# A change to a kernel

A Trainium2 kernel in raw Bass. Each change is traced through the code before it is run; then its result is given, and at the end why.

## The inputs

From the reference program:

~~~python
D_MODEL = 1024
BATCH = 1
SEQ = 512
DEPTH = 1
DEC_BATCH = 8
DEC_SEQ = 8
PAST_LEN = 2048
PAGE_SIZE = 128
MLA_HEADS = 8
MLA_Q_RANK = 256
MLA_KV_RANK = 128
MLA_NOPE = 64
MLA_ROPE = 32
MLA_V = 64
DSA_HEADS = 8
DSA_KV_HEADS = 2
DSA_HEAD_DIM = 64
IDX_HEADS = 8
IDX_DIM = 64
DSA_TOPK_MAX = 256
MIX_WIDTH = MLA_HEADS * MLA_V + DSA_HEADS * DSA_HEAD_DIM
IN_SPLITS = (MLA_Q_RANK, MLA_KV_RANK, MLA_ROPE, DSA_HEADS * DSA_HEAD_DIM, DSA_KV_HEADS * DSA_HEAD_DIM,
             DSA_KV_HEADS * DSA_HEAD_DIM, IDX_HEADS * IDX_DIM, IDX_HEADS, IDX_DIM)
IN_WIDTH = sum(IN_SPLITS)
N_MEM = 256
X_HEADS = 4
X_HEAD_DIM = 64
PEER_HEADS = 8
PEER_N_KEYS = 128
PEER_N_EXPERTS = PEER_N_KEYS * PEER_N_KEYS
PEER_KEY_DIM = 256
PEER_TOPK = 16
PEER_TOKEN_BLOCK = 256
ROPE_THETA = 10000.0
NORM_EPS = 1e-6
Q_BLOCK = 128
kernel_name = 'mla_dsa_peer_hybrid_step'
~~~

The reference program's inputs, by name, type and shape:

~~~text
x_prompt: float32 [1, 512, 1024]
x_sample: float32 [8, 8, 1024]
cache_mla_ckv: float32 [1, 160, 128, 128]
cache_mla_kr: float32 [1, 160, 128, 32]
cache_dsa_kv: float32 [1, 160, 128, 2, 2, 64]
cache_dsa_idx: float32 [1, 160, 128, 64]
cache_mem_k: float32 [1, 8, 256, 4, 64]
cache_mem_v: float32 [1, 8, 256, 4, 64]
page_table: int32 [8, 16]
mem_prompt: float32 [1, 256, 1024]
norm_mix: float32 [1, 1024]
w_in: float32 [1, 1024, 1768]
mla_q_norm: float32 [1, 256]
w_uq: float32 [1, 256, 768]
mla_kv_norm: float32 [1, 128]
w_uk: float32 [1, 128, 8, 64]
w_uv: float32 [1, 128, 8, 64]
w_o: float32 [1, 1024, 1024]
norm_mem: float32 [1, 1024]
mem_norm: float32 [1, 1024]
wq_x: float32 [1, 1024, 256]
wk_x: float32 [1, 1024, 256]
wv_x: float32 [1, 1024, 256]
wo_x: float32 [1, 256, 1024]
norm_ffn: float32 [1, 1024]
w_pq: float32 [1, 1024, 2048]
peer_keys: float32 [1, 8, 2, 128, 128]
peer_u: float32 [1, 16384, 1024]
peer_v: float32 [1, 16384, 1024]
norm_final: float32 [1024]
~~~

## The kernel

This version passes the check below. Parts that the changes do not touch are left out, as marked.

~~~python
from contextlib import ExitStack
import numpy as np
import concourse.bass as bass
from concourse import mybir
from concourse.alu_op_type import AluOpType as ALU
F32 = mybir.dt.float32
F32R = mybir.dt.float32r
BF16 = mybir.dt.bfloat16
U32 = mybir.dt.uint32
I32 = mybir.dt.int32
ACT = mybir.ActivationFunctionType
AX = mybir.AxisListType.X
P = 128
D = 1024
KD = D // P
SEQ, NB, NQ = 512, 8, 8
NS = NB * NQ
NTOK = SEQ + NS
# ... lines 19 to 31 left out
NKEY, PH, PK = 128, 8, 16
BANK = 512
C_ID, C_IOTA, C_CAUSAL, C_NEW, C_SAME, C_COS, C_SIN = 0, 128, 256, 384, 448, 960, 1280
C_ALL = 1600
def rows(t):
    return P if t < NBLK - 1 else NS
def toks(t):
    return slice(t * P, t * P + rows(t))
def block_a(nc, T, h, sems):
    ctx = ExitStack()
    with ctx:
        def sb(name, shape, dt=F32):
            return ctx.enter_context(nc.sbuf_tensor(name, shape, dt))
        def sem(name):
            return sems.enter_context(nc.semaphore(name))
        PS = ctx.enter_context(nc.psum_tensor("psA", [P, 8 * BANK], F32))
        def bank(b, n=BANK, at=0, p0=0, p1=P):
            return PS[p0:p1, b * BANK + at:b * BANK + at + n]
# ... lines 50 to 137 left out
        S = {n: sem(n) for n in names}
# ... lines 139 to 144 left out
        def keys_of(u):
            kind, t, i = u
# ... lines 147 to 151 left out
        NORM = {"mix": (0, 5, 0), "mem": (5, 2, 2 * KD), "xmem": (7, 5, KD)}
# ... lines 153 to 159 left out
        block = ctx.enter_context(nc.Block())
        @block.sync
        def _(sp):
# ... lines 163 to 167 left out
            sp.dma_start(gkv[:], T["mla_kv_norm"].broadcast_to([P, P])).then_inc(S["gk_in"], 16)
# ... lines 169 to 171 left out
            for dst, name in ((w_uqn, "w_uqn"), (w_uqr, "w_uqr"), (w_ukT, "w_ukT"), (w_uv, "w_uv")):
                sp.dma_start(dst, T[name]).then_inc(S["wsm_in"], 16)
            for t in range(NBLK):
# ... lines 175 to 178 left out
                for name, c, n in (("ckv", CKV, 128), ("kr", KR, 32), ("kv", DK, 256), ("idx", IK, 64)):
                    dst = T[f"new_{name}_p"][toks(t), :] if t < 4 else T[f"new_{name}_s"]
                    sp.dma_start(dst, proj[0:R, t, c:c + n]).then_inc(S["out_st"], 16)
# ... lines 182 to 232 left out
        def _(pool):
            pool.memset(st[:, 156:158], -0.5).then_inc(S["half_ready"], 1)
            pool.memset(bdq[:], 0.0).then_inc(S["c16"], 1)
            def norm_rstd(stage):
                base, n, _ = NORM[stage]
                for t in range(n):
                    u, R = base + t, nrows(stage, t)
                    pool.wait_ge(S["sq_done"], u + 1)
                    nc.gpsimd.tensor_scalar(st[0:R, 40 + u:41 + u], st[0:R, u:u + 1], 1.0 / D, EPS,
                                            ALU.mult, ALU.add).then_inc(S["ms_done"], 1)
                    pool.wait_ge(S["ms_done"], u + 1)
                    nc.gpsimd.tensor_tensor(st[0:R, 80 + u:81 + u], st[0:R, 40 + u:41 + u],
                                            st[0:R, 156:157], ALU.pow).then_inc(S["rstd_done"], 1)
            pool.wait_ge(S["half_ready"], 1)
            norm_rstd("mix")
            pool.wait_ge(S["cst_in"], 16)
            for t in range(NBLK):
                R = rows(t)
                pool.wait_ge(S["sq2_done"], t + 1)
                for j, n in ((0, 256), (1, 128)):
                    c = 120 + 2 * t + j
                    nc.gpsimd.tensor_scalar(st[0:R, c:c + 1], st[0:R, c:c + 1], 1.0 / n, EPS,
                                            ALU.mult, ALU.add).then_inc(S["ms2_done"], 1)
                pool.wait_ge(S["ms2_done"], 2 * t + 2)
                nc.gpsimd.tensor_tensor(st[0:R, 140 + 2 * t:142 + 2 * t], st[0:R, 120 + 2 * t:122 + 2 * t],
                                        st[0:R, 156:158], ALU.pow).then_inc(S["rstd2_done"], 1)
                pool.wait_ge(S["rp_dve"], t + 1)
                if t >= 1:
                    pool.wait_ge(S["tA_mm"], 2 * t - 1)
                nc.gpsimd.tensor_copy(kk[0:R, 0:128].rearrange("p (a c) -> p a c", a=4),
                                      proj[0:R, t, KR:KR + 32].unsqueeze(1).broadcast_to([R, 4, 32]))\
                    .then_inc(S["ioA"], 1)
                nc.gpsimd.tensor_copy(kk[0:R, 128:256].rearrange("p (a c) -> p a c", a=2),
                                      proj[0:R, t, IK:IK + 64].unsqueeze(1).broadcast_to([R, 2, 64]))\
                    .then_inc(S["rp_pool"], 1)
            norm_rstd("mem")
            norm_rstd("xmem")
        @block.scalar
        def _(act):
            def norm_scale(stage):
                base, n, _ = NORM[stage]
# ... lines 274 to 320 left out
            for p in range(4):
                act.wait_ge(S["up_mm"], p + 1)
                nc.scalar.activation(qnT[:, p, :], bank(2 * (p % 2), NTOK), ACT.Copy).then_inc(S["up_ev"], 1)
            for t in range(4):
                act.wait_ge(S["vm_mm"], t + 1)
                nc.scalar.activation(Vm[:, t, :], bank(6 + t % 2), ACT.Copy).then_inc(S["vm_ev"], 1)
# ... lines 327 to 341 left out
            def probs_out(i, u):
# ... lines 343 to 346 left out
                nc.scalar.activation(PT[:, i % 2, 0:L], bank(2 + i % 2, L), ACT.Copy).then_inc(S["at_PT"], 1)
# ... lines 348 to 361 left out
            for i in range(NB):
                p, kind = divmod(i, 2)
# ... lines 364 to 383 left out
            for c in range(2):
                act.wait_ge(S["qx_mm"], c + 1)
                nc.scalar.activation(qxT[:, c, :], bank(2 + 2 * c, NTOK), ACT.Copy).then_inc(S["qx_ev"], 1)
            attention(n_self, n_self + n_cross)
        @block.vector
        def _(dve):
# ... lines 390 to 407 left out
            def rope(eng_sem, R, t, x, out, nh, half):
                n = nh * 2 * half
                step = 32 // half
# ... lines 411 to 413 left out
                A = ropeA[0:R, 0:n].rearrange("p (h a c) -> p h a c", h=nh, a=2)
# ... lines 415 to 425 left out
            for t in range(NBLK):
# ... lines 427 to 444 left out
                V.scalar_tensor_tensor(out=proj[0:R, t, CKV:CKV + 128], in0=proj[0:R, t, CKV:CKV + 128],
                                       scalar=st[0:R, 141 + 2 * t:142 + 2 * t], in1=gkv[0:R, :],
                                       op0=ALU.mult, op1=ALU.mult).then_inc(S["ckv_done"], 1)
                dve.wait_ge(S["tB_mm"], 2 * t + 1)
                gain = gcol[:, 4 * KD:4 * KD + 2].unsqueeze(2).broadcast_to([P, 2, R])
                V.tensor_tensor(cqT[:, :, toks(t)], bank(7, 2 * R).rearrange("p (a r) -> p a r", a=2), gain,
                                ALU.mult).then_inc(S["tB_ev"], 1)
# ... lines 452 to 490 left out
            for i in range(24):
# ... lines 492 to 496 left out
                if hd == 0:
                    V.tensor_scalar(acc, relu[:, i % 2, 0:L], iw, None, ALU.mult).then_inc(S["ix_acc"], 1)
                else:
                    dve.wait_ge(S["ix_acc"], i)
                    V.scalar_tensor_tensor(out=acc, in0=relu[:, i % 2, 0:L], scalar=iw, in1=acc,
                                           op0=ALU.mult, op1=ALU.add).then_inc(S["ix_acc"], 1)
            taken = [0]
            def top_k(x, m, k):
                base = taken[0]
                with dve.Fori(0, k // 8) as r:
                    V.max(m, x).then_inc(S["tk"], 1)
                    dve.wait_ge(S["tk"], base + 2 * r + 1)
                    dve.nop(nofuse=True)
                    V.match_replace(x, m, x, TAKEN).then_inc(S["tk"], 1)
                    dve.wait_ge(S["tk"], base + 2 * r + 2)
                    dve.nop(nofuse=True)
                taken[0] += 2 * (k // 8)
            for t in range(1, 4):
# ... lines 515 to 517 left out
                V.tensor_tensor(acc[:, L - P:L], acc[:, L - P:L], causal, ALU.add).then_inc(S["tk"], 1)
                taken[0] += 1
                dve.wait_ge(S["tk"], taken[0])
# ... lines 521 to 541 left out
            def heads_out(i, u):
                kind, t, hd = u
# ... lines 544 to 571 left out
            V.tensor_tensor(selE, same.rearrange("p (b h t) -> p b h t", b=NB, h=8),
                            proj[0:NS, 4, IW:IW + 8].unsqueeze(1).unsqueeze(3).broadcast_to([NS, NB, 8, NQ]),
                            ALU.mult).then_inc(S["sel_E"], 1)
# ... lines 575 to 583 left out
            V.tensor_scalar(mbs, sw, -2e38, NEG, ALU.is_ge, ALU.mult).then_inc(S["mbs_done"], 1)
# ... lines 585 to 597 left out
            for i in range(NB):
                p, kind = divmod(i, 2)
# ... lines 600 to 602 left out
                V.tensor_scalar(ssm[:, 1, i:i + 1], ssm[:, 0, i:i + 1], -(MLA_SCALE, DSA_SCALE)[kind],
                                None, ALU.mult).then_inc(S["ss_nb"], 1)
# ... lines 605 to 620 left out
            for i in range(2 * NBLK):
# ... lines 622 to 625 left out
                V.tensor_tensor(hs, bank(2 + i % 2, p1=R), hs, ALU.add).then_inc(S["h_done"], 1)
# ... lines 627 to 640 left out
            for i in range(2 * NBLK):
# ... lines 642 to 645 left out
                V.tensor_tensor(hs, bank(i % 2, p1=R), hs, ALU.add).then_inc(S["hx_done"], 1)
            dve.wait_ge(S["hx_done"], 2 * NBLK)
        @block.tensor
        def _(pe):
            M = nc.tensor.matmul
            TR = nc.tensor.transpose
            def norm_transpose(stage):
                base, n, _ = NORM[stage]
# ... lines 654 to 665 left out
            pe.wait_ge(S["win_in"], 16 * KD)
# ... lines 667 to 755 left out
            for t in range(4):
                if t >= 2:
                    pe.wait_ge(S["vm_ev"], t - 1)
                M(bank(6 + t % 2), kT[:, 0, toks(t)], w_uv, start=True, stop=True).then_inc(S["vm_mm"], 1)
# ... lines 760 to 766 left out
            def scores(i, u):
                kind, t, hd = u
# ... lines 769 to 804 left out
            def values(i, u):
                kind, t, hd = u
# ... lines 807 to 853 left out
            def head_sum(i):
# ... lines 855 to 857 left out
                M(bank(kc, n, p1=NS), Dp[:, p, :], relus[:, i % 2, 0:n], start=(p == 0), stop=(p == 3),
                  skip_group_check=True).then_inc(S["xi_sc"], 1)
# ... lines 860 to 878 left out
            def pair_scores(i):
                p, kind = divmod(i, 2)
# ... lines 881 to 888 left out
                for b2 in range(2):
                    b = 2 * p + b2
                    for kc in range(5):
# ... lines 892 to 907 left out
                        else:
# ... lines 909 to 916 left out
                            last = M(out, same16[:, b, :], mbs[:, kc * 512:kc * 512 + n], start=False, stop=True,
                                     skip_group_check=True)
# ... lines 919 to 931 left out
            def pair_values(i, c):
                p, kind = divmod(i, 2)
# ... lines 934 to 940 left out
                for b2 in range(2):
                    out = bank(7, 64, 64 * b2)
                    first = (c == 0)
# ... lines 944 to 948 left out
                    else:
                        v = proj[0:NS, 4, (CKV, DV)[kind]:(CKV, DV)[kind] + P]
                        last = M(out, v, PTs[0:NS, k % 2, 64 * b2:64 * b2 + 64], start=False, stop=(b2 == 1),
                                 skip_group_check=True)
# ... lines 953 to 995 left out
            for c in range(2):
                for lo, hi in ((0, SEQ), (SEQ, NTOK)):
                    for k in range(KD):
                        o = (2 + 2 * c) * BANK
                        last = M(PS[:, o + lo:o + hi], wqx[:, k, c * P:(c + 1) * P], xT[:, k, lo:hi],
                                 start=(k == 0), stop=(k == KD - 1))
# ... lines 1002 to 1009 left out
            for i in range(2 * NBLK):
                t, half = divmod(i, 2)
                R = rows(t)
                if i >= 2:
                    pe.wait_ge(S["hx_done"], i - 1)
                for c in range(2):
# ... lines 1016 to 1022 stand in the diff
            return ctx.enter_context(nc.sbuf_tensor(name, shape, dt))
        PS = ctx.enter_context(nc.psum_tensor("psB", [P, 8 * BANK], F32))
        def bank(b, n=BANK, at=0, p0=0, p1=P):
            return PS[p0:p1, b * BANK + at:b * BANK + at + n]
        cst = sb("cstB", [P, 256])
        gcol = sb("gcolB", [P, KD])
# ... lines 1029 to 1031 left out
        keysT = sb("keysT", [P, 2 * PH, NKEY])
# ... lines 1033 to 1035 left out
        qT = sb("qT", [P, 2, NTOK])
        sc = sb("sc", [P, NBLK, 2 * PH, NKEY])
# ... lines 1038 to 1042 left out
        gi = sb("gi", [P, PH, PK], U32)
        ga = sb("gaB", [P, 2, PH * PK], U32)
        gf = sb("gfB", [P, 2, PH * PK])
        hit = sb("hit", [P, PH, PK, PK])
        sel = sb("selB", [P, 3, PH * PK])
        gs = sb("gsB", [P, 2, PH])
# ... lines 1049 to 1055 stand in the diff
        block = ctx.enter_context(nc.Block())
        @block.sync
        def _(sp):
            sp.dma_start(cst[:], T["cst"][:, 0:256]).then_inc(S["cst_in"], 16)
            sp.dma_start(gcol[:], T["gcol"][:, 3 * KD:4 * KD]).then_inc(S["cst_in"], 16)
            sp.dma_start(keysT[:], T["keysT"]).then_inc(S["key_in"], 16)
            for u in range(NHP):
                if u >= 2:
                    sp.wait_ge(S["wl_done"], u - 1)
                sp.dma_start(wraw[:, u % 2, :], T["w_pq"][u]).then_inc(w_in[u % 2], 16)
        @block.gpsimd
        def _(pool):
            pool.memset(st[:, 19:20], -0.5).then_inc(S["st_half"], 1)
            pool.wait_ge(S["st_half"], 1)
            for t in range(NBLK):
                R = rows(t)
                pool.wait_ge(S["sq_done"], t + 1)
                nc.gpsimd.tensor_scalar(st[0:R, 5 + t:6 + t], st[0:R, t:t + 1], 1.0 / D, EPS, ALU.mult, ALU.add)\
                    .then_inc(S["ms_done"], 1)
                pool.wait_ge(S["ms_done"], t + 1)
                nc.gpsimd.tensor_tensor(st[0:R, 10 + t:11 + t], st[0:R, 5 + t:6 + t], st[0:R, 19:20], ALU.pow)\
                    .then_inc(S["rstd_done"], 1)
        @block.scalar
        def _(act):
            A = nc.scalar.activation
# ... lines 1081 to 1103 left out
            for u in range(NHP + 2):
                if u < NHP:
                    act.wait_ge(w_in[u % 2], 16 * (u // 2 + 1))
                    if u >= 2:
                        act.wait_ge(S["q_mm"], u - 1)
                    A(wh[:, u % 2, :], wraw[:, u % 2, :], ACT.Copy).then_inc(S["wh_done"], 1)
                v = u - 1
                if 0 <= v < NHP:
                    act.wait_ge(S["q_mm"], v + 1)
                    if v >= 2:
                        act.wait_ge(S["s_mm"], v - 1)
                    A(qT[:, v % 2, :], bank(2 + 2 * (v % 2), NTOK), ACT.Copy).then_inc(S["q_ev"], 1)
                v = u - 2
                if v >= 0:
                    act.wait_ge(S["s_mm"], v + 1)
                    A(sc[:, 0:4, v, :], bank(6).rearrange("p (t k) -> p t k", t=4), ACT.Copy)\
                        .then_inc(S["s_ev"], 1)
                    A(sc[0:NS, 4, v, :], bank(7, P, p1=NS), ACT.Copy).then_inc(S["s_ev"], 1)
            for t in range(NBLK):
                R = rows(t)
                act.wait_ge(S["ex_in"], t + 1)
                A(sel[0:R, 2, :], sel[0:R, 2, :], ACT.Exp).then_inc(S["ex_done"], 1)
# ... lines 1126 to 1131 stand in the diff
            dve.wait_ge(S["cst_in"], 32)
            def low(t, half):
                R = rows(t)
                dve.wait_ge(S["xh_done"], 2 * t + half + 1)
                dst = (slice(None), slice(4 * half, 4 * half + 4), toks(t))
                V.tensor_tensor(xl[dst], xf[:, half, :, 0:R], xh[dst].bitcast(F32), ALU.subtract)\
                    .then_inc(S["xl_done"], 1)
            for t in range(NBLK):
                R = rows(t)
                for half in range(2):
# ... lines 1142 to 1145 left out
                    V.tensor_tensor(xf[:, half, :, 0:R], bank(half, 4 * R).rearrange("p (a r) -> p a r", a=4),
                                    gcol[:, 4 * half:4 * half + 4].unsqueeze(2).broadcast_to([P, 4, R]), ALU.mult)\
# ... lines 1148 to 1150 left out
            for u in range(NHP):
                dve.wait_ge(S["wh_done"], u + 1)
                V.tensor_tensor(wl[:, u % 2, :], wraw[:, u % 2, :], wh[:, u % 2, :].bitcast(F32), ALU.subtract)\
                    .then_inc(S["wl_done"], 1)
            done = [0]
            def then(ins):
                ins.then_inc(S["tk"], 1)
                done[0] += 1
                dve.wait_ge(S["tk"], done[0])
# ... lines 1160 to 1172 left out
            dve.wait_ge(S["s_ev"], 2 * NHP)
            for t in range(NBLK):
# ... lines 1175 to 1182 left out
                if t >= 1:
                    dve.wait_ge(S["sT_mm"], t)
                g3 = sel[0:R, 2, :].rearrange("p (h k) -> p h k", h=PH)
                V.tensor_tensor(g3, gv[0:R], gv[0:R, :, 0:1].broadcast_to([R, PH, PK]), ALU.subtract)\
                    .then_inc(S["ex_in"], 1)
# ... lines 1188 to 1192 left out
                for a in range(2):
                    rank = gf[0:R, a, :].rearrange("p (h k) -> p h k", h=PH)
                    then(V.tensor_tensor(hit[0:R].rearrange("p h k c -> p (h k) c"),
                                         gf[0:R, a, :].unsqueeze(2).broadcast_to([R, PH * PK, PK]),
                                         iota16[0:R, :].unsqueeze(1).broadcast_to([R, PH * PK, PK]), ALU.is_equal))
                    then(V.tensor_tensor(hit[0:R], hit[0:R],
                                         f4[:, :, a, :].unsqueeze(2).broadcast_to([R, PH, PK, PK]), ALU.mult))
                    then(V.reduce_sum(sel[0:R, a, :], hit[0:R].rearrange("p h k c -> p (h k) c"), AX))
                dve.wait_ge(S["ex_done"], t + 1)
                then(V.reduce_sum(gs[0:R, 0, :], g3, AX))
# ... lines 1203 to 1213 stand in the diff
            pe.wait_ge(S["cst_in"], 32)
            for t in range(NBLK):
                R = rows(t)
                pe.wait_ge(S["xs_done"], t + 1)
                for half in range(2):
# ... lines 1219 to 1227 left out
            def key_scores(u):
                pe.wait_ge(S["q_ev"], u + 1)
                if u >= 1:
                    pe.wait_ge(S["s_ev"], 2 * u)
# ... lines 1232 to 1235 left out
                last.then_inc(S["s_mm"], 1)
            for u in range(NHP):
                pe.wait_ge(S["wl_done"], u + 1)
                if u >= 2:
                    pe.wait_ge(S["q_ev"], u - 1)
                for lo, hi in ((0, SEQ), (SEQ, NTOK)):
                    o = (2 + 2 * (u % 2)) * BANK
                    for k in range(KD):
                        c = slice(k * P, (k + 1) * P)
                        for w, x in ((wh, xh), (wl, xh), (wh, xl)):
                            last = M(PS[:, o + lo:o + hi], w[:, u % 2, c], x[:, k, lo:hi],
                                     start=(k == 0 and w is wh and x is xh), stop=(k == KD - 1 and x is xl))
                last.then_inc(S["q_mm"], 1)
                if u >= 1:
                    key_scores(u - 1)
            key_scores(NHP - 1)
            for t in range(NBLK):
# ... lines 1253 to 1268 stand in the diff
            return ctx.enter_context(nc.sbuf_tensor(name, shape, dt))
        PS = ctx.enter_context(nc.psum_tensor("psC", [P, 8 * BANK], F32))
# ... lines 1271 to 1277 stand in the diff
        Ul = sb("Ul", [P, 2, D], F32R)
        Vh = sb("Vh", [P, 2, D], F32R)
        Vl = sb("Vl", [P, 2, D], F32R)
        ge = sb("ge", [P, NGMAX])
# ... lines 1282 to 1367 stand in the diff
            dve.wait_ge(S["iota_in"], 16)
            def low_u(s, k):
                dve.wait_ge(S["hU"], s + 1)
                V.tensor_tensor(Ul[:, k, :], rU[:, k, :], Uh[:, k, :].bitcast(F32), ALU.subtract)\
                    .then_inc(S["lU"], 1)
            def low_v(s, k):
# ... lines 1374 to 1500 stand in the diff
        def sb(name, shape, dt=F32):
            return ctx.enter_context(nc.sbuf_tensor(name, shape, dt))
        st = sb("stD", [P, 20])
        junk = sb("junk", [P, NBLK, D])
        gfin = sb("gfin", [P, D])
        y = sb("y", [P, NBLK, D])
        S = {n: sems.enter_context(nc.semaphore("d_" + n)) for n in "g_in st_half sq ms rstd y_done y_out".split()}
        block = ctx.enter_context(nc.Block())
        @block.sync
        def _(sp):
            sp.dma_start(gfin[:], T["norm_final"].broadcast_to([P, D])).then_inc(S["g_in"], 16)
            for t in range(NBLK):
                sp.wait_ge(S["y_done"], t + 1)
                dst = T["y_p"][toks(t), :] if t < 4 else T["y_s"]
                sp.dma_start(dst, y[0:rows(t), t, :]).then_inc(S["y_out"], 16)
            sp.wait_ge(S["y_out"], 16 * NBLK)
        @block.scalar
        def _(act):
            for t in range(NBLK):
                R = rows(t)
                nc.scalar.activation(junk[0:R, t, :], h[0:R, t, :], ACT.Square, accum_out=st[0:R, t:t + 1])\
                    .then_inc(S["sq"], 1)
        @block.gpsimd
        def _(pool):
            pool.memset(st[:, 19:20], -0.5).then_inc(S["st_half"], 1)
            pool.wait_ge(S["st_half"], 1)
            for t in range(NBLK):
                R = rows(t)
                pool.wait_ge(S["sq"], t + 1)
                nc.gpsimd.tensor_scalar(st[0:R, 5 + t:6 + t], st[0:R, t:t + 1], 1.0 / D, EPS, ALU.mult, ALU.add)\
                    .then_inc(S["ms"], 1)
                pool.wait_ge(S["ms"], t + 1)
                nc.gpsimd.tensor_tensor(st[0:R, 10 + t:11 + t], st[0:R, 5 + t:6 + t], st[0:R, 19:20], ALU.pow)\
                    .then_inc(S["rstd"], 1)
        @block.vector
        def _(dve):
            dve.wait_ge(S["g_in"], 16)
            for t in range(NBLK):
                R = rows(t)
                dve.wait_ge(S["rstd"], t + 1)
                nc.vector.scalar_tensor_tensor(out=y[0:R, t, :], in0=h[0:R, t, :], scalar=st[0:R, 10 + t:11 + t],
                                               in1=gfin[0:R, :], op0=ALU.mult, op1=ALU.mult)\
                    .then_inc(S["y_done"], 1)
def build(nc, T):
    ctx = ExitStack()
    with ctx:
# ... lines 1547 to 1556 stand in the diff
    c = np.zeros((P, C_ALL), np.float32)
    c[:, C_ID:C_ID + P] = np.eye(P)
    c[:, C_IOTA:C_IOTA + P] = np.arange(P)
    q, k = np.arange(P)[:, None], np.arange(P)[None, :]
    c[:, C_CAUSAL:C_CAUSAL + P] = np.where(k <= q, 0, NEG)
# ... lines 1562 to 1576 left out
def kernel(**inputs):
# ... lines 1578 to 1625 left out
        flat[n] = (toks_, int(np.prod(s)) // toks_)
    nc = _bacc.Bacc("TRN2", target_bir_lowering=False, num_devices=1)
    T = {"n_pool": n_pool}
    arrays = {n: np.ascontiguousarray(a) for n, a in arrays.items()}
    for n, a in arrays.items():
# ... lines 1631 to 1636 stand in the diff
~~~

## The check

Each version is built for the chip and then run in the instruction-level simulator with its race detector on. The run must end, and the outputs must be finite and agree with the reference within bounds. A version can fail by a data race, a semaphore race, a deadlock, NaN or inf, wrong values, a read of memory that it has not written, or a refusal by the build. The simulator fills memory that was never written with NaN and refuses most reads of bytes that still belong to an earlier tile.

## Change 1, to the kernel above

~~~diff
--- before.py
+++ after.py
@@ -1016,7 +1016,7 @@
                     last = M(bank(i % 2, p1=R), oxT[:, c, toks(t)], wox[:, c, 512 * half:512 * half + 512],
                              start=(c == 0), stop=(c == 1))
                 last.then_inc(S["ox_mm"], 1)
-def peer_select(nc, T, h, sems, xh, xl, IT, JT, ch, cl):
+def peer_select(nc, T, h, sems, xh, xl, IT, JT, cT):
     ctx = ExitStack()
     with ctx:
         def sb(name, shape, dt=F32):
@@ -1049,7 +1049,7 @@
         ident = cst[:, 0:P]
         iota16 = cst[:, P:P + PK]
         names = """cst_in key_in st_half sq_done ms_done rstd_done xs_done tp_done xf_done xh_done xl_done
-            wh_done wl_done q_mm q_ev s_mm s_ev tk ex_in ex_done sel_done sT_mm sT_act ch_done cl_done""".split()
+            wh_done wl_done q_mm q_ev s_mm s_ev tk ex_in ex_done sel_done sT_mm sT_act""".split()
         S = {n: sems.enter_context(nc.semaphore("b_" + n)) for n in names}
         w_in = [sems.enter_context(nc.semaphore(f"b_w_in{i}")) for i in range(2)]
         NHP = 2 * PH
@@ -1126,6 +1126,7 @@
                 act.wait_ge(S["sT_mm"], t + 1)
                 A(IT[:, toks(t)], bank(0, R), ACT.Copy).then_inc(S["sT_act"], 1)
                 A(JT[:, toks(t)], bank(0, R, P), ACT.Copy).then_inc(S["sT_act"], 1)
+                A(cT[:, toks(t)], bank(1, R), ACT.Copy).then_inc(S["sT_act"], 1)
         @block.vector
         def _(dve):
             V = nc.vector
@@ -1203,11 +1204,6 @@
                 then(V.reciprocal(gs[0:R, 1, :], gs[0:R, 0, :]))
                 V.tensor_tensor(g3, g3, gs[0:R, 1, :].unsqueeze(2).broadcast_to([R, PH, PK]), ALU.mult)\
                     .then_inc(S["sel_done"], 1)
-                dve.wait_ge(S["sT_mm"], t + 1)
-                V.tensor_copy(ch[:, toks(t)], bank(1, R)).then_inc(S["ch_done"], 1)
-                dve.wait_ge(S["ch_done"], t + 1)
-                V.tensor_tensor(cl[:, toks(t)], bank(1, R), ch[:, toks(t)].bitcast(F32), ALU.subtract)\
-                    .then_inc(S["cl_done"], 1)
         @block.tensor
         def _(pe):
             M = nc.tensor.matmul
@@ -1253,16 +1249,23 @@
                 R = rows(t)
                 pe.wait_ge(S["sel_done"], t + 1)
                 if t >= 1:
-                    pe.wait_ge(S["sT_act"], 2 * t)
-                    pe.wait_ge(S["cl_done"], t)
+                    pe.wait_ge(S["sT_act"], 3 * t)
                 for a in range(3):
                     last = nc.tensor.transpose(bank(a // 2, R, (a % 2) * P), sel[0:R, a, :], ident[0:R, 0:R])
                 last.then_inc(S["sT_mm"], 1)
-def peer_dense(nc, T, h, sems, xh, xl, IT, JT, ch, cl):
-    HALF = NKEY // 2
+def peer_dense(nc, T, h, sems, xh, xl, IT, JT, cT):
     GROUPS = [(0, 2 * P, [0, 1]), (2 * P, NTOK, [2, 3, 4])]
     NGMAX = NTOK - 2 * P
-    TG = 2
+    TU = BANK // NKEY
+    CH = 32
+    UC = CH // TU
+    NU = NTOK // TU
+    UP = 2 * P // TU
+    NCH = NTOK // CH
+    QG = NKEY // 4
+    SPANS = [(0, 0, 1, 4), (0, 1, 8, 4), (0, 8, QG - 1, 2), (0, QG - 1, QG, 2),
+             (1, 0, 1, 0), (1, 1, QG - 1, 0), (1, QG - 1, QG, 0)]
+    assert UP + 8 * 4 + (QG - 8) * 2 == NU
     ctx = ExitStack()
     with ctx:
         def sb(name, shape, dt=F32):
@@ -1271,7 +1274,6 @@
         def bank(b, n=BANK, at=0, p0=0, p1=P):
             return PS[p0:p1, b * BANK + at:b * BANK + at + n]
         iota = sb("iotaC", [P, NKEY])
-        gate = sb("gate", [P, HALF, NGMAX])
         rU = sb("rU", [P, 2, D])
         rV = sb("rV", [P, 2, D])
         Uh = sb("Uh", [P, 2, D], F32R)
@@ -1282,86 +1284,135 @@
         wf = sb("wf", [P, NGMAX])
         Wh = sb("Wh", [P, 2, NGMAX], F32R)
         Wl = sb("Wl", [P, 2, NGMAX], F32R)
-        ohI = sb("ohI", [P, 2, TG, NKEY], F32R)
-        ohJ = sb("ohJ", [P, 2, TG, 2, HALF], F32R)
-        names = """iota_in oh_done oh_used gt_ev hU lU hV lV u_mm ge_done w_mul w_hi w_done v_mm
-            y_added""".split()
+        ohI = sb("ohI", [P, 2, TU, NKEY])
+        ohJ = sb("ohJ", [P, 2, TU, NKEY])
+        ohC = sb("ohC", [P, 2, TU, NKEY])
+        gst = sb("gst", [P, 2, NKEY, CH])
+        gr = sb("gr", [P, 2, NGMAX // CH, 4, CH])
+        names = """iota_in oh_done oh_mul oh_used gt_ev gw_out hU lU hV lV u_mm ge_done w_mul w_hi
+            w_done v_mm y_added""".split()
         S = {n: sems.enter_context(nc.semaphore("c_" + n)) for n in names}
         rU_in = [sems.enter_context(nc.semaphore(f"c_rU{i}")) for i in range(2)]
         rV_in = [sems.enter_context(nc.semaphore(f"c_rV{i}")) for i in range(2)]
+        gr_in = sems.enter_context(nc.semaphore("c_gr"))
         block = ctx.enter_context(nc.Block())
-        NSTEP = 2 * NKEY
-        PHASES = []
-        sets = 0
-        for g, (lo, hi, _) in enumerate(GROUPS):
-            for jh in range(2):
-                PHASES.append((g, jh, (2 * g + jh) * HALF, sets))
-                sets += (hi - lo) // TG
-        def pairs(eng, step, base, first, last):
-            with eng.Fori(first // 2, last // 2) as i:
-                for k in range(2):
-                    step(base + 2 * i + k, 2 * i + k, k)
+        def known_below(x, n):
+            return isinstance(x, int) and x < n
+        def over_quads(eng, quad):
+            for g, a, b, n in SPANS:
+                if b - a == 1:
+                    quad(g, a, n)
+                else:
+                    with eng.Fori(a, b) as i:
+                        quad(g, i, n)
+        def unit_of(i, n, r):
+            return (UP + 4 * i if n == 4 else UP + 16 + 2 * i) + r
+        def units_at(n, k):
+            return [r for r in range(n) if (r // 2 if n == 4 else r) == k]
         @block.sync
         def _(sp):
             sp.dma_start(iota[:], T["cst"][:, C_IOTA:C_IOTA + NKEY]).then_inc(S["iota_in"], 16)
             def load(s, j, k):
-                if not isinstance(s, int) or s >= 2:
+                if not known_below(s, 2):
                     sp.wait_ge(S["lU"], s - 1)
                 sp.dma_start(rU[:, k, :], T["peer_uT"][bass.ds(j, 1), :, :].rearrange("a p c -> (a p) c"))\
                     .then_inc(rU_in[k], 16)
-                if not isinstance(s, int) or s >= 2:
+                if not known_below(s, 2):
                     sp.wait_ge(S["lV"], s - 1)
                 sp.dma_start(rV[:, k, :], T["peer_v"][bass.ds(j, 1), :, :].rearrange("a p c -> (a p) c"))\
                     .then_inc(rV_in[k], 16)
+            def load_weights(g, q):
+                lo, hi, _ = GROUPS[g]
+                if not known_below(QG * g + q, 2):
+                    sp.wait_ge(S["w_mul"], 4 * (QG * g + q - 1))
+                src = T["gates"][lo // CH:hi // CH, :, bass.ds(4 * q, 4), :].rearrange("u p j n -> p u (j n)")
+                dst = gr[:, bass.ds(q % 2, 1), 0:(hi - lo) // CH, :, :].rearrange("p a u j n -> p (a u) (j n)")
+                sp.dma_start(dst, src).then_inc(gr_in, 16)
+            def loads(g, q):
+                for k in range(4):
+                    load(NKEY * g + 4 * q + k, 4 * q + k, k % 2)
             load(0, 0, 0)
             load(1, 1, 1)
-            pairs(sp, load, 0, 2, NKEY)
-            pairs(sp, load, NKEY, 0, NKEY)
+            sp.wait_ge(S["gw_out"], 16 * (UP // UC))
+            load_weights(0, 0)
+            load(2, 2, 0)
+            load(3, 3, 1)
+            with sp.Fori(1, QG) as i:
+                load_weights(0, i)
+                loads(0, i)
+            loads(1, 0)
+            sp.wait_ge(S["gw_out"], 16 * NCH)
+            load_weights(1, 0)
+            with sp.Fori(1, QG) as i:
+                load_weights(1, i)
+                loads(1, i)
+        @block.gpsimd
+        def _(pool):
+            def weigh_one_hots(u, k):
+                pool.wait_ge(S["oh_done"], u + 1)
+                if not known_below(u, 2):
+                    pool.wait_ge(S["oh_used"], u - 1)
+                w = cT[:, bass.ds(TU * u, TU)].unsqueeze(2).broadcast_to([P, TU, NKEY])
+                nc.gpsimd.tensor_tensor(ohC[:, k, :, :], ohJ[:, k, :, :], w, ALU.mult).then_inc(S["oh_mul"], 1)
+            def store(w):
+                pool.wait_ge(S["gt_ev"], UC * (w + 1))
+                pool.dma_start(T["gates"][bass.ds(w, 1), :, :, :].rearrange("u p j n -> (u p) (j n)"),
+                               gst[:, bass.ds(w % 2, 1), :, :].rearrange("p a j n -> p (a j n)"))\
+                    .then_inc(S["gw_out"], 16)
+            def chunk(w):
+                for r in range(UC):
+                    weigh_one_hots(UC * w + r, r % 2)
+                    if r == 2 and not known_below(w, 1):
+                        store(w - 1)
+            chunk(0)
+            with pool.Fori(1, NCH) as i:
+                chunk(i)
+            store(NCH - 1)
         @block.scalar
         def _(act):
             A = nc.scalar.activation
             def high_u(s, k):
                 act.wait_ge(rU_in[k], 8 * (s - k) + 16)
-                if not isinstance(s, int) or s >= 2:
+                if not known_below(s, 2):
                     act.wait_ge(S["u_mm"], s - 1)
                 A(Uh[:, k, :], rU[:, k, :], ACT.Copy).then_inc(S["hU"], 1)
             def high_v(s, k):
                 act.wait_ge(rV_in[k], 8 * (s - k) + 16)
-                if not isinstance(s, int) or s >= 2:
+                if not known_below(s, 2):
                     act.wait_ge(S["v_mm"], s - 1)
                 A(Vh[:, k, :], rV[:, k, :], ACT.Copy).then_inc(S["hV"], 1)
+            def unit_out(u, k):
+                if not known_below(u, 2 * UC):
+                    act.wait_ge(S["gw_out"], 16 * (u // UC - 1))
+                act.wait_ge(S["oh_used"], u + 1)
+                act.nop(nofuse=True)
+                dst = gst[:, bass.ds(u // UC % 2, 1), :, bass.ds(TU * (u % UC), TU)]
+                A(dst.rearrange("p a j n -> p (a n) j"), bank(4 + k).rearrange("p (n j) -> p n j", n=TU),
+                  ACT.Copy).then_inc(S["gt_ev"], 1)
             high_u(0, 0)
             high_u(1, 1)
             high_v(0, 0)
-            for g, jh, base, set0 in PHASES:
-                lo, hi, _ = GROUPS[g]
-                NG = hi - lo
-                with act.Fori(0, NG // 16) as i:
-                    for k in range(2):
-                        act.wait_ge(S["oh_used"], set0 + 8 * i + 4 * k + 4)
-                        act.nop(nofuse=True)
-                        A(gate[:, :, bass.ds(16 * i + 8 * k, 8)].rearrange("p j n -> p n j"),
-                          bank(6 + k).rearrange("p (n j) -> p n j", n=8), ACT.Copy).then_inc(S["gt_ev"], 1)
-                def gelu(s, k):
+            for r in range(2 * UC):
+                unit_out(r, r % 2)
+            with act.Fori(1, UP // (2 * UC)) as i:
+                for r in range(2 * UC):
+                    unit_out(2 * UC * i + r, r % 2)
+            def quad(g, i, n):
+                NG = GROUPS[g][1] - GROUPS[g][0]
+                end = g == 1 and isinstance(i, int) and i == QG - 1
+                for k in range(4):
+                    s = NKEY * g + 4 * i + k
                     act.wait_ge(S["u_mm"], s + 1)
-                    act.wait_ge(S["w_mul"], s)
-                    A(ge[:, 0:NG], bank(6 + k, NG), ACT.Gelu).then_inc(S["ge_done"], 1)
-                def step(s, c, k):
-                    gelu(s, k)
-                    high_u(s + 2, k)
-                    high_v(s + 1, 1 - k)
-                if base + HALF < NSTEP:
-                    if base == 0:
-                        step(0, 0, 0)
-                        step(1, 1, 1)
-                        pairs(act, step, base, 2, HALF)
-                    else:
-                        pairs(act, step, base, 0, HALF)
-                else:
-                    pairs(act, step, base, 0, HALF - 2)
-                    gelu(NSTEP - 2, 0)
-                    high_v(NSTEP - 1, 1)
-                    gelu(NSTEP - 1, 1)
+                    if not known_below(s, 1):
+                        act.wait_ge(S["w_mul"], s)
+                    A(ge[:, 0:NG], bank(6 + k % 2, NG), ACT.Gelu).then_inc(S["ge_done"], 1)
+                    if not (end and k >= 2):
+                        high_u(s + 2, k % 2)
+                    if not (end and k == 3):
+                        high_v(s + 1, 1 - k % 2)
+                    for r in units_at(n, k - 2):
+                        unit_out(unit_of(i, n, r), r % 2)
+            over_quads(act, quad)
         @block.vector
         def _(dve):
             V = nc.vector
@@ -1374,127 +1425,110 @@
                 dve.wait_ge(S["hV"], s + 1)
                 V.tensor_tensor(Vl[:, k, :], rV[:, k, :], Vh[:, k, :].bitcast(F32), ALU.subtract)\
                     .then_inc(S["lV"], 1)
+            def one_hots(u, k):
+                if not known_below(u, 2):
+                    dve.wait_ge(S["oh_used"], u - 1)
+                keys = iota[:].unsqueeze(1).broadcast_to([P, TU, NKEY])
+                col = bass.ds(TU * u, TU)
+                V.tensor_tensor(ohJ[:, k, :, :], keys, JT[:, col].unsqueeze(2).broadcast_to([P, TU, NKEY]),
+                                ALU.is_equal)
+                V.tensor_tensor(ohI[:, k, :, :], keys, IT[:, col].unsqueeze(2).broadcast_to([P, TU, NKEY]),
+                                ALU.is_equal).then_inc(S["oh_done"], 1)
             low_u(0, 0)
             low_u(1, 1)
             low_v(0, 0)
-            for g, jh, base, set0 in PHASES:
+            one_hots(0, 0)
+            one_hots(1, 1)
+            with dve.Fori(1, UP // 2) as i:
+                for r in range(2):
+                    one_hots(2 * i + r, r)
+            def quad(g, i, n):
                 lo, hi, blocks = GROUPS[g]
                 NG = hi - lo
-                def one_hots(q, n, k):
-                    if not isinstance(q, int) or q >= 2:
-                        dve.wait_ge(S["oh_used"], q - 1)
-                    for a in range(TG):
-                        col = bass.ds(lo + n + a, 1)
-                        V.tensor_scalar(ohI[:, k, a, :], iota[:], IT[:, col], None, ALU.is_equal)
-                        V.tensor_scalar(ohJ[:, k, a, 0, :], iota[:, jh * HALF:(jh + 1) * HALF], JT[:, col],
-                                        ch[:].bitcast(F32)[:, col], ALU.is_equal, ALU.mult)
-                        last = V.tensor_scalar(ohJ[:, k, a, 1, :], iota[:, jh * HALF:(jh + 1) * HALF], JT[:, col],
-                                               cl[:].bitcast(F32)[:, col], ALU.is_equal, ALU.mult)
-                    last.then_inc(S["oh_done"], 1)
-                if set0 == 0:
-                    for q in range(4):
-                        one_hots(q, TG * q, q % 2)
-                with dve.Fori(1 if set0 == 0 else 0, NG // 8) as i:
-                    for q in range(4):
-                        one_hots(set0 + 4 * i + q, 8 * i + TG * q, q % 2)
-                dve.wait_ge(S["gt_ev"], (set0 + NG // TG) // 4)
-                def weigh(s, c, k):
+                end = g == 1 and isinstance(i, int) and i == QG - 1
+                dve.wait_ge(gr_in, 16 * (QG * g + i + 1))
+                for k in range(4):
+                    s = NKEY * g + 4 * i + k
                     dve.wait_ge(S["ge_done"], s + 1)
-                    dve.wait_ge(S["w_done"], s)
-                    V.tensor_tensor(wf[:, 0:NG], ge[:, 0:NG], gate[:, bass.ds(c, 1), 0:NG].rearrange("p a n -> p (a n)"),
-                                    ALU.mult).then_inc(S["w_mul"], 1)
+                    if not known_below(s, 1):
+                        dve.wait_ge(S["w_done"], s)
+                    w = gr[:, bass.ds(i % 2, 1), 0:NG // CH, k, :].rearrange("p a u n -> p (a u) n")
+                    V.tensor_tensor(wf[:, 0:NG].rearrange("p (u n) -> p u n", n=CH),
+                                    ge[:, 0:NG].rearrange("p (u n) -> p u n", n=CH), w, ALU.mult)\
+                        .then_inc(S["w_mul"], 1)
                     dve.wait_ge(S["w_mul"], s + 1)
-                    if not isinstance(s, int) or s >= 2:
+                    if not known_below(s, 2):
                         dve.wait_ge(S["v_mm"], s - 1)
-                    V.tensor_copy(Wh[:, k, 0:NG], wf[:, 0:NG]).then_inc(S["w_hi"], 1)
+                    V.tensor_copy(Wh[:, k % 2, 0:NG], wf[:, 0:NG]).then_inc(S["w_hi"], 1)
                     dve.wait_ge(S["w_hi"], s + 1)
-                    V.tensor_tensor(Wl[:, k, 0:NG], wf[:, 0:NG], Wh[:, k, 0:NG].bitcast(F32), ALU.subtract)\
-                        .then_inc(S["w_done"], 1)
-                def step(s, c, k):
-                    weigh(s, c, k)
-                    low_u(s + 2, k)
-                    low_v(s + 1, 1 - k)
-                if base + HALF < NSTEP:
-                    if base == 0:
-                        step(0, 0, 0)
-                        step(1, 1, 1)
-                        pairs(dve, step, base, 2, HALF)
-                    else:
-                        pairs(dve, step, base, 0, HALF)
-                else:
-                    pairs(dve, step, base, 0, HALF - 2)
-                    weigh(NSTEP - 2, HALF - 2, 0)
-                    low_v(NSTEP - 1, 1)
-                    weigh(NSTEP - 1, HALF - 1, 1)
-                if jh == 1:
-                    dve.wait_ge(S["v_mm"], base + HALF)
+                    V.tensor_tensor(Wl[:, k % 2, 0:NG], wf[:, 0:NG], Wh[:, k % 2, 0:NG].bitcast(F32),
+                                    ALU.subtract).then_inc(S["w_done"], 1)
+                    if not (end and k >= 2):
+                        low_u(s + 2, k % 2)
+                    if not (end and k == 3):
+                        low_v(s + 1, 1 - k % 2)
+                    for r in units_at(n, k):
+                        one_hots(unit_of(i, n, r), r % 2)
+                if isinstance(i, int) and i == QG - 1:
+                    dve.wait_ge(S["v_mm"], NKEY * (g + 1))
                     for b, t in enumerate(blocks):
                         R = rows(t)
                         V.tensor_tensor(h[0:R, t, :], PS[0:R, 2 * b * BANK:2 * (b + 1) * BANK], h[0:R, t, :],
                                         ALU.add).then_inc(S["y_added"], 1)
+            over_quads(dve, quad)
         @block.tensor
         def _(pe):
             M = nc.tensor.matmul
-            for g, jh, base, set0 in PHASES:
-                lo, hi, blocks = GROUPS[g]
-                NG = hi - lo
-                if base > 0:
-                    pe.wait_ge(S["ge_done"], base)
-                def tokens8(u, k):
-                    if not isinstance(u, int) or u >= 2:
-                        pe.wait_ge(S["gt_ev"], u - 1)
-                    for q in range(4):
-                        pe.wait_ge(S["oh_done"], 4 * u + q + 1)
-                        for a in range(TG):
-                            o = bank(6 + k, HALF, (TG * q + a) * HALF)
-                            M(o, ohI[:, q % 2, a, :], ohJ[:, q % 2, a, 0, :], start=True, stop=False)
-                            last = M(o, ohI[:, q % 2, a, :], ohJ[:, q % 2, a, 1, :], start=False, stop=True)
-                        last.then_inc(S["oh_used"], 1)
-                if set0 == 0:
-                    tokens8(0, 0)
-                    tokens8(1, 1)
-                with pe.Fori(1 if set0 == 0 else 0, NG // 16) as i:
-                    for k in range(2):
-                        tokens8(set0 // 4 + 2 * i + k, k)
-                pe.wait_ge(S["gt_ev"], (set0 + NG // TG) // 4)
-                def up(s, k):
-                    pe.wait_ge(S["lU"], s + 1)
-                    if not isinstance(s, int) or s >= 2:
-                        pe.wait_ge(S["ge_done"], s - 1)
-                    for d in range(KD):
-                        c = slice(d * P, (d + 1) * P)
-                        for a, x in ((Uh, xh), (Ul, xh), (Uh, xl)):
-                            last = M(bank(6 + k, NG), a[:, k, c], x[:, d, lo:hi],
-                                     start=(d == 0 and a is Uh and x is xh), stop=(d == KD - 1 and x is xl))
-                    last.then_inc(S["u_mm"], 1)
-                def down(s, k, first=False, final=False):
-                    pe.wait_ge(S["w_done"], s + 1)
-                    pe.wait_ge(S["lV"], s + 1)
-                    for b, t in enumerate(blocks):
-                        R = rows(t)
-                        for n in range(2):
-                            c = slice(n * 512, (n + 1) * 512)
-                            for a, w, v in ((0, Wh, Vh), (1, Wl, Vh), (2, Wh, Vl)):
-                                last = M(bank(2 * b + n, p1=R), w[:, k, b * P:b * P + R], v[:, k, c],
-                                         start=(first and a == 0), stop=(final and a == 2),
-                                         skip_group_check=True)
-                    last.then_inc(S["v_mm"], 1)
-                up(base, 0)
-                if jh == 0:
-                    if g == 1:
+            def weights(u, k):
+                pe.wait_ge(S["oh_mul"], u + 1)
+                if not known_below(u, 2):
+                    pe.wait_ge(S["gt_ev"], u - 1)
+                for a in range(TU):
+                    last = M(bank(4 + k, NKEY, a * NKEY), ohI[:, k, a, :], ohC[:, k, a, :], start=True, stop=True)
+                last.then_inc(S["oh_used"], 1)
+            weights(0, 0)
+            weights(1, 1)
+            with pe.Fori(1, UP // 2) as i:
+                for r in range(2):
+                    weights(2 * i + r, r)
+            def up(g, s, k):
+                lo, hi, _ = GROUPS[g]
+                pe.wait_ge(S["lU"], s + 1)
+                if not known_below(s, 2):
+                    pe.wait_ge(S["ge_done"], s - 1)
+                for d in range(KD):
+                    c = slice(d * P, (d + 1) * P)
+                    for a, x in ((Uh, xh), (Ul, xh), (Uh, xl)):
+                        last = M(bank(6 + k, hi - lo), a[:, k, c], x[:, d, lo:hi],
+                                 start=(d == 0 and a is Uh and x is xh), stop=(d == KD - 1 and x is xl))
+                last.then_inc(S["u_mm"], 1)
+            def down(g, s, k, first, final):
+                pe.wait_ge(S["w_done"], s + 1)
+                pe.wait_ge(S["lV"], s + 1)
+                for b, t in enumerate(GROUPS[g][2]):
+                    R = rows(t)
+                    for n in range(2):
+                        c = slice(n * 512, (n + 1) * 512)
+                        for a, w, v in ((0, Wh, Vh), (1, Wl, Vh), (2, Wh, Vl)):
+                            last = M(bank(2 * b + n, p1=R), w[:, k, b * P:b * P + R], v[:, k, c],
+                                     start=(first and a == 0), stop=(final and a == 2),
+                                     skip_group_check=True)
+                last.then_inc(S["v_mm"], 1)
+            def quad(g, i, n):
+                s0 = NKEY * g + 4 * i
+                first, final = (isinstance(i, int) and i == x for x in (0, QG - 1))
+                if first:
+                    up(g, s0, 0)
+                for k in range(4):
+                    if not (final and k == 3):
+                        up(g, s0 + k + 1, 1 - k % 2)
+                    if first and g == 1 and k == 0:
                         pe.wait_ge(S["y_added"], len(GROUPS[0][2]))
-                    up(base + 1, 1)
-                    down(base, 0, first=True)
-                    up(base + 2, 0)
-                    down(base + 1, 1)
-                with pe.Fori(1 if jh == 0 else 0, HALF // 2 - 1) as i:
-                    up(base + 2 * i + 1, 1)
-                    down(base + 2 * i, 0)
-                    up(base + 2 * i + 2, 0)
-                    down(base + 2 * i + 1, 1)
-                up(base + HALF - 1, 1)
-                down(base + HALF - 2, 0)
-                down(base + HALF - 1, 1, final=(jh == 1))
+                        pe.wait_ge(S["gt_ev"], NU)
+                    down(g, s0 + k, k % 2, first and k == 0, final and k == 3)
+                    for r in units_at(n, k - 1):
+                        weights(unit_of(i, n, r), r % 2)
+            over_quads(pe, quad)
 def final_norm(nc, T, h, sems):
     ctx = ExitStack()
     with ctx:
@@ -1547,10 +1581,9 @@
         h = ctx.enter_context(nc.sbuf_tensor("h", [P, NBLK, D], F32))
         block_a(nc, T, h, ctx)
         x = [ctx.enter_context(nc.sbuf_tensor(n, [P, KD, NTOK], F32R)) for n in ("xh", "xl")]
-        IJ = [ctx.enter_context(nc.sbuf_tensor(n, [P, NTOK], F32)) for n in ("IT", "JT")]
-        c = [ctx.enter_context(nc.sbuf_tensor(n, [P, NTOK], F32R)) for n in ("ch", "cl")]
-        peer_select(nc, T, h, ctx, *x, *IJ, *c)
-        peer_dense(nc, T, h, ctx, *x, *IJ, *c)
+        IJ = [ctx.enter_context(nc.sbuf_tensor(n, [P, NTOK], F32)) for n in ("IT", "JT", "cT")]
+        peer_select(nc, T, h, ctx, *x, *IJ)
+        peer_dense(nc, T, h, ctx, *x, *IJ)
         final_norm(nc, T, h, ctx)
 HEADS = [0, 4, 1, 5, 2, 6, 3, 7]
 def constants():
@@ -1631,6 +1664,7 @@
         T[n] = nc.dram_tensor("in_" + n, a.shape, mybir.dt.from_np(a.dtype), kind="ExternalInput").ap()
     for n, s in flat.items():
         T[n] = nc.dram_tensor("out_" + n, s, F32, kind="ExternalOutput").ap()
+    T["gates"] = nc.dram_tensor("gates", (NTOK // 32, P, NKEY, 32), F32, kind="Internal").ap()
     build(nc, T)
     r = _run(nc, [{"in_" + n: a for n, a in arrays.items()}], core_ids=[0])
     return tuple(np.asarray(r.results[0]["out_" + n]).reshape(s) for n, s in outs.items())
~~~

### Trace

1. Hunks in order.
 - `peer_select` signature: `ch, cl` become `cT`; semaphores `ch_done`, `cl_done` go.
 - ACT copies `bank(1, R)` to `cT` with a third `sT_act` increment.
 - DVE loses its `ch`/`cl` writes and their waits; PE waits `sT_act >= 3 * t`.
 - `peer_dense` constants: TU=4, CH=32, UC=8, NU=144, UP=64, NCH=18, QG=32, and `SPANS`.
 - Buffers: `gate` goes; `ohC`, `gst`, `gr` come, and `ohI`/`ohJ` become F32. Semaphores `oh_mul`, `gw_out`, `gr_in` are new.
 - SP gains `load_weights` from DRAM `gates`; Pool gains `weigh_one_hots` and `store`.
 - ACT gains `unit_out` from banks 4/5 to `gst`; DVE and PE are reorganised into quads.
 - `build` allocates `cT`; `kernel` declares internal DRAM `gates` as (18, 128, 128, 32).

2. Does `cT` have a writer, and is bank 1 protected? ACT writes it after `sT_mm >= t+1`. For t=1 PE waits `sT_act >= 3`, which covers the reads of `bank(0, R)`, `bank(0, R, P)` and `bank(1, R)` for block 0. For t=4 it waits 12, four blocks of three. The old `cl_done` wait is replaced by that third increment. `sel` is protected from the next DVE write by `sT_mm >= t`. This closes.

3. Do the unit counts cover 576 tokens? Units 0 to 63 are the prologue. Quads 0 to 7 take four each: `UP + 4 * i + r` gives 64 to 95. Quads 8 to 31 take two each: `UP + 16 + 2 * i + r` gives 96 at i=8 and 143 at i=31, r=1. The total is 144. The last unit reads columns 572 to 575 of `IT`, `JT` and `cT`, within bounds.

4. Space and operands. Per partition, the three one-hots take 12288 bytes, `gst` 32768, `gr` 10240, six row buffers 49152, `iota`/`ge`/`wf`/`Wh`/`Wl` 8192, `h` 20480, `xh`/`xl` 36864, and `IT`/`JT`/`cT` 6912. The sum is 176896, below about 208 KiB. Pool multiplies only SBUF operands, and the Pool DMA touches SBUF and DRAM. A unit writes four pieces of 128 fp32, exactly one bank, 4 or 5. Group 0 `down` uses banks 0 to 3 and `up` uses 6 and 7. Group 1 takes banks 4 and 5 only after `pe.wait_ge(S["gt_ev"], NU)`. No overlap of banks appears.

5. Are the one-hot buffers reused safely? At u=2 DVE waits `oh_used >= 1`, so PE finished unit 0. PE had waited `oh_mul >= 1`, so Pool finished reading `ohJ` slot 0. Pool overwrites `ohC` slot 0 after the same `oh_used`. PE overwrites bank 4 after `gt_ev >= 1`. The rotation closes for u=2 and likewise for u=62.

6. Can the prologue run through? DVE issues `one_hots(0, 0)`, `one_hots(1, 1)`, then `dve.Fori(1, UP // 2)` with units 2 to 63. Its `oh_done` ends at 64. PE issues units 0 to 63 before its quads; ACT evacuates 0 to 63. Middle trip w=3: Pool handles units 24, 25, 26, then `store(2)`, then 27 to 31. `store(2)` waits `gt_ev >= 24`, reachable once ACT has drained units 0 to 23. ACT at u=32 waits `gw_out >= 48`, met by stores 0, 1 and 2. The middle flows.

7. What does the end of the prologue need? DVE enters `quad(0, 0, 4)` and first executes `dve.wait_ge(gr_in, 16 * (QG * g + i + 1))`, that is `gr_in >= 16`. The only increment of `gr_in` is in `load_weights`. SP reaches `load_weights(0, 0)` only after `sp.wait_ge(S["gw_out"], 16 * (UP // UC))`, that is 128, eight full stores, 0 to 7.

8. Who issues `store(7)`, and when? The Pool code is `for r in range(UC): weigh_one_hots(...)` with `if r == 2 and not known_below(w, 1): store(w - 1)`. `chunk(1)` to `chunk(7)` issue stores 0 to 6, so `gw_out` reaches 112. `store(7)` sits in `chunk(8)` behind `weigh_one_hots(64)`, `(65)` and `(66)`. The first of those executes `pool.wait_ge(S["oh_done"], 65)`.

9. Could `oh_done` reach 65 otherwise? The only increment is in `one_hots`. The next call after unit 63 is in quad 0, after the weights of key k=0, hence behind the `gr_in` wait of step 7. Thus DVE waits for SP's load, SP waits for Pool's eighth store, and Pool waits for DVE's unit 64. `gw_out` stands at 112, `oh_done` at 64 and `gr_in` at 0. The separate `store(NCH - 1)` comes after the whole loop, so it cannot help. The cycle involves no timing choice.

10. Do PE and ACT offer a way out? PE can run `up` for keys 0 and 1, then `down(0, 0, ...)` waits `w_done >= 1`, which needs DVE. ACT runs the first gelu, then for key 1 waits `w_mul >= 1`. Neither increments `oh_done`, `gw_out` or `gr_in`. Both stop as well.

11. Are DMA completions told apart? ACT at u=16 waits `gw_out >= 16` for `store(0)`. `store(1)` needs `gt_ev >= 16` and unit 18 weighed (`oh_used >= 17`), none of which implies that `store(0)` completed. Both may be in flight on one semaphore. The Trainium skill's DMA page says such a count can be filled by the later DMA's early engines. `gr_in` has the same form: quad q's load waits only for `w_mul` of quad q-2. A 2 MiB store should normally finish within a chunk of eight units, so an actual mix is only possible, though an ordering check might report it. `gr_in` is never reached.

12. Other DRAM order: `load_weights(1, 0)` waits `gw_out >= 288`, all 18 stores, so reads of `gates` follow their writers by count. `(u p)` rows and the 32-token chunks match between store and load. The values look consistent.

13. Weighing: the DVE, SP, Pool cycle at unit 64 is certain on every schedule. The shared-semaphore hazard on `gw_out` is schedule-dependent and is the main rival for the first report. The forecast is a hang at the start of quad 0.

Verdict before the run: it deadlocks (chance of passing: 3 in 100).

### Result

The version failed with a semaphore race.

~~~text
SemaphoreRace: Pool (I-13971) increments semaphore 229:c_gw_out from 16 to 32 and is not ordered after Activation (I-14102)'s wait for it >= 16, which can be met by Pool (I-13971) (incremented it to 16) and also by this update: on hardware the wait may pass after either.
~~~

## Trying a fix

Step 11 found it: I-14102 is Activation's `gw_out` >= 16 wait; both I-13971 entries are Pool's looped store, raising 0 to 16, then 16 to 32. Each store must follow its predecessor's completion; `gr_in` needs likewise. Steps 7 to 9's cycle and SP's `loads(1, 0)` order also need mending.

~~~diff
--- before.py
+++ after.py
@@ -1326,4 +1326,5 @@
                 if not known_below(QG * g + q, 2):
                     sp.wait_ge(S["w_mul"], 4 * (QG * g + q - 1))
+                    sp.wait_ge(gr_in, 16 * (QG * g + q))
                 src = T["gates"][lo // CH:hi // CH, :, bass.ds(4 * q, 4), :].rearrange("u p j n -> p u (j n)")
                 dst = gr[:, bass.ds(q % 2, 1), 0:(hi - lo) // CH, :, :].rearrange("p a u j n -> p (a u) (j n)")
@@ -1341,7 +1342,10 @@
                 load_weights(0, i)
                 loads(0, i)
-            loads(1, 0)
+            load(NKEY, 0, 0)
+            load(NKEY + 1, 1, 1)
             sp.wait_ge(S["gw_out"], 16 * NCH)
             load_weights(1, 0)
+            load(NKEY + 2, 2, 0)
+            load(NKEY + 3, 3, 1)
             with sp.Fori(1, QG) as i:
                 load_weights(1, i)
@@ -1357,12 +1361,14 @@
             def store(w):
                 pool.wait_ge(S["gt_ev"], UC * (w + 1))
+                if not known_below(w, 1):
+                    pool.wait_ge(S["gw_out"], 16 * w)
                 pool.dma_start(T["gates"][bass.ds(w, 1), :, :, :].rearrange("u p j n -> (u p) (j n)"),
                                gst[:, bass.ds(w % 2, 1), :, :].rearrange("p a j n -> p (a j n)"))\
                     .then_inc(S["gw_out"], 16)
             def chunk(w):
+                if not known_below(w, 1):
+                    store(w - 1)
                 for r in range(UC):
                     weigh_one_hots(UC * w + r, r % 2)
-                    if r == 2 and not known_below(w, 1):
-                        store(w - 1)
             chunk(0)
             with pool.Fori(1, NCH) as i:
~~~

Each `gw_out` or `gr_in` increment now follows those counted earlier. `store(7)` precedes unit 64 and needs only `gt_ev` 64, so `gw_out` reaches 128. At the group boundary, key 131's V load needs `lV` 130, produced only after `gr_in` 528; loading weights before keys 130 and 131 breaks that cycle. No buffer grows. The remaining risks are the register-valued waits for zero and faults in quads the first run never reached; passing is more likely than not. Chance of passing: 77 in 100.

The patched version ran through, but was refused by a rule of the check.

~~~text
negative_wait: it waits on a semaphore against a negative constant, or a register that may be negative, for which a chip waits for ever: leave such a wait out: ['Activation_tmp_14111', 'Activation_tmp_14123', 'Activation_tmp_14135', 'Activation_tmp_14147', 'Activation_tmp_14159', 'Activation_tmp_14171', 'Activation_tmp_14183', 'Activation_tmp_14195', 'Activa
loaded_wait: it waits on a semaphore against a value that is loaded from memory and that nothing bounds; a chip waits for ever on a negative one: load it with value_load(min_val=, max_val=), which asserts them, or wait against max(value, 0): ['Activation_tmp_14111', 'Activation_tmp_14123', 'Activation_tmp_14135', 'Activation_tmp_14147', 'Activation_tmp_14159', 'Activation_tmp_14171', 'Activation_tmp_14183', 'Activation_tmp_14195', 'Activa
~~~

### A second try, on top of the first

The first try's races and deadlocks are gone: the version ran through. The rule now names Activation registers, spaced by 12; both lists are cut. The likely source is `unit_out`, unrolled 16 times per trip, whose wait is `16 * (u // UC - 1)`: from u = 16 it is at least 16, but the division probably hides that bound; every other Activation wait printed in this block is linear in the loop index. The wait is now redundant. Before unit 8c is weighed, for c >= 2, `store(c - 1)` waits `gw_out` >= 16(c - 1), so store c - 2 has completed. Then `oh_mul` orders PE, and `oh_used` >= u + 1 orders Activation's write to the same `gst` slot. Removing the wait keeps the protection and needs no division in any wait.

~~~diff
--- before.py
+++ after.py
@@ -1389,6 +1389,4 @@
                 A(Vh[:, k, :], rV[:, k, :], ACT.Copy).then_inc(S["hV"], 1)
             def unit_out(u, k):
-                if not known_below(u, 2 * UC):
-                    act.wait_ge(S["gw_out"], 16 * (u // UC - 1))
                 act.wait_ge(S["oh_used"], u + 1)
                 act.nop(nofuse=True)
~~~

Slot reuse stays ordered through Pool, PE and Activation: for unit 16, store 0 completes, Pool weighs, PE multiplies, then Activation writes. Removing a wait cannot add a deadlock, and space is unchanged. The cut lists may also hold Pool or SP registers; their linear waits reach zero at index 1 but never go below it. A rule that cannot prove this is the chief remaining risk, and a modest one beside the complete earlier run. Chance of passing: 84 in 100.

The patched version passed the check.

The pass, not run on a chip, confirms the combination; no hunk was tested alone. It cures the race but adds order: every store but the last now comes before three weighings that it used to follow, so unit 8c is weighed only after Activation has drained the units before it. The cycle needed only `store(7)` moved, but the second try rests on the move for chunks 2 to 7 and 10 to 17 too: without it, Pool could weigh unit 8c before it has waited for store c - 2, and nothing would then keep Activation from overwriting that store's `gst` slot. "Each store must follow its predecessor's completion" is too strict: a store ordered after Activation's wait would be safe too. "`gr_in` needs likewise" is false: `sp.wait_ge(S["lV"], s - 1)` already orders each next weights load after DVE's `gr_in` wait. "needs only `gt_ev` 64" is false: `store(7)` also waits `gw_out` >= 112.

## Why change 1 failed

By the settled rule, a later increment is safe when it is ordered after the wait, or after the increments that the wait counted. Pool's stores had neither order. Before the change the weights stayed in `gate` in SBUF, so no store was counted at all, and the row loads kept a semaphore for each slot.

The first try met a second rule, from its message: a wait's value must be shown not to be negative. A true lower bound is not enough where the checker cannot derive it.

On a chip. The Trainium skill's DMA page says early engine completions of a later DMA can fill a shared count, so ACT could overwrite slot 0 of `gst` while `store(0)` still reads it.

The trace in hindsight. Step 11 found the pair and cited the right rule, but called the mix "only possible" because a store is normally quick. Step 13 then ranked it below the cycle. The checker judges ordering, not duration, and u=16 comes before unit 64.

The cycle of steps 7 to 9 holds on recount. The patched version removes it, but no run shows the cycle itself. Step 10 names the wrong stop for ACT: after the first gelu, `high_u(2, 0)` waits `rU_in[0] >= 32`, and SP issues `load(2, 2, 0)` only behind its `gw_out` wait, so ACT never reaches key 1's `w_mul` wait. Its conclusion that ACT offers no way out stands.

Step 11's "`gr_in` has the same form" is false. Before quad 1's weights load, `load(3, 3, 1)` waits `lV >= 2`, and `low_v(1, 1)` follows DVE's `gr_in >= 16` wait. Later quads repeat this.

No step visited `loads(1, 0)` ahead of `load_weights(1, 0)`. The first try found and broke that second cycle, which no run reached.

To carry over. When successive DMAs share one counting semaphore and another engine waits for intermediate values, check that each next DMA is issued only after the earlier wait has passed or the earlier DMA was awaited. A fast transfer is no ordering, and such a race at an early unit can be reported ahead of a deadlock at a later one.
